# A change to a kernel

A Trainium2 kernel in Tile. Each change is traced through the code before it is run; then its result is given, and at the end why.

## The inputs

From the reference program:

~~~python
D_MODEL = 1024
BATCH = 1
SEQ = 1024
DEPTH = 1
GRID_W = 64
CTX_LEN = 256
N_MIXERS = 2
M_HEADS = 4
M_DV = D_MODEL // M_HEADS
M_DK = M_DV // 2
M_CHUNK = 128
M_PROJ = 2 * M_HEADS * M_DK + 2 * M_HEADS * M_DV + 4 * M_HEADS
F_GROUPS = 8
F_GROUP_DIM = D_MODEL // F_GROUPS
FFN_DIM = 2816
CONV_W = 3
EPS = 1e-6
kernel_name = "hybrid_mlstm_fourier_dit_block"
_drawn_inputs = setup_inputs
def setup_inputs(seed: int = 0) -> dict:
    key = jax.random.key(seed)
    ks = jax.random.split(key, 24)
    D, F = D_MODEL, FFN_DIM
    NA = (DEPTH + N_MIXERS - 1) // N_MIXERS
    NB = DEPTH // N_MIXERS
    nrm = jax.random.normal
    x = nrm(ks[0], (BATCH, SEQ, D), jnp.float32)
    c = nrm(ks[1], (BATCH, D), jnp.float32)
    ctx = nrm(ks[2], (BATCH, CTX_LEN, D), jnp.float32)
    c_ctx = nrm(ks[3], (D,), jnp.float32)
    ada_w = nrm(ks[4], (DEPTH, D, 6 * D), jnp.float32) * D ** -0.5
    ada_b = 0.02 * nrm(ks[5], (DEPTH, 6 * D), jnp.float32)
    pre_mix_g = 1.0 + 0.05 * nrm(ks[6], (DEPTH, D), jnp.float32)
    post_mix_g = 1.0 + 0.05 * nrm(ks[7], (DEPTH, D), jnp.float32)
    pre_ffn_g = 1.0 + 0.05 * nrm(ks[8], (DEPTH, D), jnp.float32)
    post_ffn_g = 1.0 + 0.05 * nrm(ks[9], (DEPTH, D), jnp.float32)
    ffn_up_w = nrm(ks[10], (DEPTH, D, 2 * F), jnp.float32) * D ** -0.5
    ffn_conv_w = nrm(ks[11], (DEPTH, CONV_W, F), jnp.float32) * CONV_W ** -0.5
    ffn_conv_b = 0.02 * nrm(ks[12], (DEPTH, F), jnp.float32)
    ffn_down_w = nrm(ks[13], (DEPTH, F, D), jnp.float32) * F ** -0.5
    m_in_w = nrm(ks[14], (NA, D, M_PROJ), jnp.float32) * D ** -0.5
    lin_b = 0.02 * nrm(ks[15], (NA, M_PROJ - 4 * M_HEADS), jnp.float32)
    f_base = jnp.linspace(3.0, 6.0, M_HEADS, dtype=jnp.float32)
    gn = 0.1 * nrm(ks[16], (NA, 4, M_HEADS), jnp.float32)
    gate_b = gn + jnp.stack([jnp.zeros_like(f_base), f_base, jnp.zeros_like(f_base), f_base])[None]
    m_in_b = jnp.concatenate([lin_b, gate_b.reshape(NA, 4 * M_HEADS)], axis=-1)
    m_norm_g = 1.0 + 0.05 * nrm(ks[17], (NA, M_HEADS * M_DV), jnp.float32)
    m_out_w = nrm(ks[18], (NA, M_HEADS * M_DV, D), jnp.float32) * (M_HEADS * M_DV) ** -0.5
    f_out_w = nrm(ks[19], (NB, D, D), jnp.float32) * D ** -0.5
    f_out_b = 0.02 * nrm(ks[20], (NB, D), jnp.float32)
    return {"x": x, "c": c, "ctx": ctx, "c_ctx": c_ctx,
            "ada_w": ada_w, "ada_b": ada_b,
            "pre_mix_g": pre_mix_g, "post_mix_g": post_mix_g,
            "pre_ffn_g": pre_ffn_g, "post_ffn_g": post_ffn_g,
            "ffn_up_w": ffn_up_w, "ffn_conv_w": ffn_conv_w, "ffn_conv_b": ffn_conv_b,
            "ffn_down_w": ffn_down_w,
            "m_in_w": m_in_w, "m_in_b": m_in_b, "m_norm_g": m_norm_g, "m_out_w": m_out_w,
            "f_out_w": f_out_w, "f_out_b": f_out_b}
def setup_inputs(seed=0):
    import zlib
    import numpy as np
    out = dict(_drawn_inputs(seed))
    spreads = {}
    factors = {'ffn_conv_b': 7.751}
    for name, (base, spread) in spreads.items():
        noise = np.random.default_rng([zlib.crc32(name.encode()), seed]).standard_normal(out[name].shape)
        drawn = base * np.exp(spread * noise) if base else spread * noise
        out[name] = __import__('jax').numpy.asarray(drawn.astype(out[name].dtype))
    for name, factor in factors.items():
        out[name] = (out[name] * factor).astype(out[name].dtype)
    return out
~~~

## The kernel

This version passes the check below. Parts that the changes do not touch are left out, as marked.

~~~python
from contextlib import ExitStack
import concourse.bass as bass
import concourse.tile as tile
from concourse import bass_utils, mybir
from concourse.masks import make_identity
from concourse._compat import with_exitstack
F32 = mybir.dt.float32
F32R = mybir.dt.float32r
AF = mybir.ActivationFunctionType
ALU = mybir.AluOpType
AX = mybir.AxisListType
P = 128
D = 1024
T = 1024
TC = 256
H = 4
DK = 128
DV = 256
VA = DV + 2
F = 2816
KT = D // P
NF = F // P
NCH = T // P
NJ = NCH + 2
GW = 64
EPS = 1e-6
NEG = -1.0e30
U_Q, U_K, U_O = 0, 4, 8
U_V = 16
U_OUT = U_V + 6
U_UP = U_OUT + 8
U_DN = U_UP + 2 * NF
N_UNITS = U_DN + NF
C_ADAB = 0
C_QB, C_KB, C_OB = 48, 52, 56
C_NG = 64
C_PREMIX, C_POSTMIX, C_PREFFN, C_POSTFFN = 72, 80, 88, 96
C_CW = 104
C_CB = C_CW + 3 * NF
N_COLS = C_CB + NF
@with_exitstack
def kernel_body(
# ... lines 43 to 53 stand in the diff
):
# ... lines 55 to 61 stand in the diff
    PS = psum.tile([P, 8, 512], F32, name="PS")
    O_QKV = (0, 4884)
    O_CB = O_QKV[1] + 4884
# ... lines 65 to 77 stand in the diff
    make_identity(nc, ident)
    ones = const.tile([P, 1], F32, name="ones")
    dve.memset(ones, 1.0)
    mhalf = const.tile([P, 4], F32, name="mhalf")
    dve.memset(mhalf, -0.5)
    cols = const.tile([P, N_COLS], F32, name="cols")
    nc.sync.dma_start(cols, cols_in)
    mask = const.tile([P, 2, P], F32, name="mask")
    dve.memset(mask, 0.0)
    pool.affine_select(mask[:, 0], mask[:, 0], pattern=[[1, P]], compare_op=ALU.is_ge,
                       fill=NEG, base=0, channel_multiplier=-1)
    pool.affine_select(mask[:, 1], mask[:, 1], pattern=[[-1, P]], compare_op=ALU.is_ge,
                       fill=NEG, base=0, channel_multiplier=1)
    qkb = const.tile([P, 4], F32, name="qkb")
    KS = DK ** -0.5
    dve.tensor_scalar(qkb, cols[:, C_KB:C_KB + 4], KS, None, op0=ALU.mult)
    A1 = const.tile([P, 2, KT], F32, name="A1")
    B1 = const.tile([P, 2, KT], F32, name="B1")
    A2 = const.tile([P, KT], F32, name="A2")
    B2 = const.tile([P, KT], F32, name="B2")
# ... lines 98 to 124 stand in the diff
        pe.matmul(o, lh, rl, start=False, stop=False)
        pe.matmul(o, ll, rh, start=False, stop=last)
    def mtile_k(bank, un, kt, t0, n, first, last):
        hi, lo = un
        mm3(PS[:, bank, :n],
            (hi[:, kt * P:(kt + 1) * P], lo[:, kt * P:(kt + 1) * P]),
            (xT(kt, 0, t0, n), xT(kt, 1, t0, n)), first, last)
    def q_ap(h, t0, n):
        o = O_QKV[h % 2]
        return a(o + t0, n)
    def k_ap(h, t0, n):
        o = O_QKV[h % 2] + 1024
        return a(o + t0, n)
    def v_ap(h):
        o = O_QKV[h % 2] + 2304
        return a(o, NJ * VA).rearrange("p (c v) -> p c v", v=VA)
    def evac_q(h, bank, t0, n):
# ... lines 142 to 169 stand in the diff
        s = accs[:, 0:1] if which == 0 else accs[:, 2:3]
        t = accs[:, 1:2] if which == 0 else accs[:, 3:4]
        ada_unit(2 * kt, which, s)
        ada_unit(2 * kt + 1, which, t)
        dve.scalar_tensor_tensor(s, s, cols[:, C_ADAB + 2 * kt:C_ADAB + 2 * kt + 1], ones,
# ... lines 175 to 206 stand in the diff
        return acc_i[0]
    B_TR, B_S, B_NUM, B_DC = 3, 4, 5, 7
    GT = const.tile([P, NJ, 16], F32, name="GT")
# ... lines 210 to 216 stand in the diff
    def v_chunk(h, vu, n, c):
        bank = acc_bank()
        for kt in range(KT):
            (hi, lo), o = vu[kt]
            mm3(PS[:, bank, :n],
                (xT(kt, 0, c * P, P), xT(kt, 1, c * P, P)),
                (hi[:, o:o + n], lo[:, o:o + n]), kt == 0, kt == KT - 1)
        dve.tensor_tensor(v_ap(h)[:, c, 0:DV], PS[:, bank, :DV], vb[:, :DV], op=ALU.add)
        if h == 0:
            j = c - 8 if c >= 8 else c + 2
            dve.tensor_tensor(GT[:, j], PS[:, bank, DV:272], vb[:, DV:272], op=ALU.add)
    def load_vb(h):
        nc.sync.dma_start(vb[:, :DV], vbias_in[:, h * DV:(h + 1) * DV].broadcast_to([P, DV]))
# ... lines 230 to 248 stand in the diff
            if not rest:
                return
            u = rest.pop(0)
            i = u - 16
            ada_unit(u, 0, accs[:, 4 + i:5 + i])
            if not rest:
                b = cols[:, C_ADAB + 16:C_ADAB + 48]
                r = accs[:, 4:36]
                dve.tensor_tensor(r, r, b, op=ALU.add)
                dve.tensor_copy(B2, accs[:, 4:12])
                dve.scalar_tensor_tensor(A2, accs[:, 12:20], 1.0, cols[:, C_PREFFN:C_PREFFN + KT],
# ... lines 260 to 275 stand in the diff
    a_t = const.tile([P, P], F32, name="a_t")
    def g4(t):
        return t.rearrange("p (d r) -> p d r", d=2)[:, :, :40].rearrange("p d (h j) -> p d h j", h=4)
    gtmp = [O_BC + i * P for i in range(14)]
    cum = a(gtmp[0], 2 * P).rearrange("p (d t) -> p d t", d=2)
    dve.tensor_scalar(cum, mask, 1.0, None, op0=ALU.add)
    dve.tensor_scalar(cum, cum, 0.0, None, op0=ALU.max)
    LI, FF, E1, LF, BB, ML, MM, CMR, CMT, Z1, Z2 = [a(o, P) for o in gtmp[2:13]]
    for t in (LI, FF, u_t):
        dve.memset(t, 0.0)
    for t, o in ((LI, 0), (FF, 4)):
        g = g4(t)
        dve.tensor_copy(g[:, 0], GT[:, :, o:o + 4].rearrange("p j h -> p h j"))
        dve.tensor_copy(g[:, 1, :, 0:2], GT[:, 1::-1, 8 + o:12 + o].rearrange("p j h -> p h j"))
        dve.tensor_copy(g[:, 1, :, 2:], GT[:, 9:1:-1, 8 + o:12 + o].rearrange("p j h -> p h j"))
    dve.scalar_tensor_tensor(E1, FF, -1.0, FF, op0=ALU.mult, op1=ALU.min)
    act.activation(E1, E1, AF.Exp)
    act.activation(E1, E1, AF.Ln, bias=1.0)
    dve.scalar_tensor_tensor(LF, FF, 0.0, E1, op0=ALU.min, op1=ALU.subtract)
    gb = PS[:, B_TR]
    for d in range(2):
        pe.matmul(gb[:, d * 64:(d + 1) * 64], cum[:, d], LF[:, d * 64:(d + 1) * 64], start=True, stop=True)
    pe.matmul(gb[:, 128:256], ones.broadcast_to([P, P]), LF, start=True, stop=True)
    dve.tensor_copy(BB, gb[:, 0:128])
    dve.tensor_copy(Z1, gb[:, 128:256])
    dve.tensor_tensor(u_t, LI, BB, op=ALU.subtract)
    pe.transpose(gb[:, 0:128], u_t, ident)
# ... lines 303 to 309 left out
    pe.transpose(gb[:, 0:128], CMR, ident)
    pe.matmul(gb[:, 128:256], cml.broadcast_to([P, P]), ident, start=True, stop=True)
    dve.tensor_copy(CMT, gb[:, 0:128])
    dve.tensor_copy(E1, gb[:, 128:256])
    dve.tensor_scalar(g4(E1)[:, :, :, 0], g4(E1)[:, :, :, 0], 0.0, None, op0=ALU.max)
    dve.memset(LF, 0.0)
    dve.memset(g4(LF)[:, :, :, 0], NEG)
    dve.tensor_copy(g4(LF)[:, 0, :, 1:], g4(Z1)[:, 0, :, :9])
    dve.tensor_copy(g4(LF)[:, 1, :, 1:], g4(Z1)[:, 1, :, :9])
    dve.tensor_tensor_scan(ML, LF, E1, 0.0, op0=ALU.add, op1=ALU.max)
    dve.memset(MM, 0.0)
    for d in range(2):
        dve.tensor_tensor(g4(MM)[:, d, :, 1:], g4(ML)[:, d, :, :9], g4(Z1)[:, d, :, :9], op=ALU.add)
    dve.tensor_tensor(a_t, MM, ML, op=ALU.subtract)
    dve.tensor_tensor(ws_t, u_t, ML, op=ALU.subtract)
    dve.tensor_tensor(CMT, CMT, MM, op=ALU.max)
    dve.tensor_tensor(Z1, MM, CMT, op=ALU.subtract)
    dve.scalar_tensor_tensor(fl_t, BB, -1.0, CMT, op0=ALU.mult, op1=ALU.subtract)
    act.activation(a_t, a_t, AF.Exp)
    act.activation(ws_t, ws_t, AF.Exp)
    act.activation(fl_t, fl_t, AF.Exp)
    act.activation(Z1, Z1, AF.Exp)
    pe.transpose(gb[:, 0:128], CMT, ident)
    pe.transpose(gb[:, 128:256], Z1, ident)
    mw = a(O_BC + 2048, 2 * P)
# ... lines 335 to 343 stand in the diff
            c = j + 8 if j < 2 else j - 2
        else:
            c = 9 - j
        ctr[0] += 1
        kp = wk(1024 + (ctr[0] % 3) * P, P)
        col = 64 * d + 10 * h + j
        pe.transpose(PS[:, B_TR, :P], k_ap(h, c * P, P), ident)
        act.activation(kp, PS[:, B_TR, :P], AF.Copy, scale=ws_t[:, col:col + 1])
        pe.matmul(PS[:, B_DC, :257], kp, v_ap(h)[:, c, :257], start=True, stop=True)
        if src is None:
            dve.tensor_copy(dst, PS[:, B_DC, :257])
        else:
            dve.scalar_tensor_tensor(dst, src, a_t[:, col:col + 1], PS[:, B_DC, :257],
                                     op0=ALU.mult, op1=ALU.add)
    def cb(i):
        return a(O_CB + i * VA, 257)
    def cf(i):
        return a(O_CF + (i % 2) * VA, 257)
    bci = [0]
    def mlstm(h):
        bc = []
        for half in range(2):
            o = O_BC + (bci[0] % 2) * 2048
            bci[0] += 1
            t = a(o, 2048).rearrange("p (d j m t) -> p d j m t", d=2, j=4, m=2)
            bc.append(t)
        def load_bc(half):
            t = bc[half]
            for d in range(2):
                j0 = (2 + 4 * half) if d == 0 else (6 - 4 * half)
                r0 = 64 * d + 10 * h + j0
# ... lines 375 to 386 stand in the diff
        for j in range(2, 9):
            i = 9 - j
            state_step(h, 1, j, cb(i), cb(i - 1))
        state_step(h, 0, 0, None, cf(0))
        state_step(h, 0, 1, cf(0), cf(1))
        load_bc(1)
        for i in range(NCH):
            half, sl = i // 4, i % 4
            t = bc[half]
            slots = (sl, 3 - sl)
            cst = (cf(i + 1), cb(i))
            E = wk((i % 2) * 512, 256).rearrange("p (d t) -> p d t", d=2)
            sT = wk((i % 2) * 512 + 256, 256).rearrange("p (d t) -> p d t", d=2)
            colj = (10 * h + 2 + i, 64 + 10 * h + 9 - i)
            pe.matmul(PS[:, B_S, :P], k_ap(h, i * P, P), q_ap(h, i * P, P), start=True, stop=True)
            for d in range(2):
                act.activation(E[:, d], t[:, d, slots[d], 0], AF.Exp, bias=u_t[:, colj[d]:colj[d] + 1])
            dve.tensor_tensor(sT, E, PS[:, B_S:B_S + 1, :P].broadcast_to([P, 2, P]), op=ALU.mult)
            for d in range(2):
                pe.matmul(PS[:, B_NUM + d, :257], t[:, d, slots[d], 1], cst[d], start=True, stop=False)
            for d in range(2):
                pe.matmul(PS[:, B_NUM + d, :257], sT[:, d], v_ap(h)[:, i, :257], start=False, stop=True)
            if i < NCH - 1:
                state_step(h, 0, 2 + i, cf(i + 1), cf(i))
            den = PS[:, B_NUM:B_NUM + 2, 256]
            r = st[:, 32 + 4 * (i % 2):34 + 4 * (i % 2)]
            step = colj[1] - colj[0]
# ... lines 414 to 463 stand in the diff
        for c in range(2):
            for j in range(4):
                ct = 4 * c + j
# ... lines 467 to 569 stand in the diff
        return aTs[f][:, lo]
    pair = [0]
    def ffn_up(f):
        bg = (pair[0] % 4) * 2
        pair[0] += 1
        for s, b in ((0, bg), (1, bg + 1)):
            hi, lo = unit(w[U_UP + 2 * f + s])
            for kt in range(KT):
                mm3(PS[:, b], (hi[:, kt * P:(kt + 1) * P], lo[:, kt * P:(kt + 1) * P]),
                    (x2(kt, 0), x2(kt, 1)), kt == 0, kt == KT - 1)
        gc = FB[:, f % 2]
        cw = [cols[:, C_CW + t * NF + f:C_CW + t * NF + f + 1] for t in range(3)]
        act.activation(gc, PS[:, bg], AF.Identity, scale=cw[1], bias=cols[:, C_CB + f:C_CB + f + 1])
        g3 = PS[:, bg].rearrange("p (r t) -> p r t", t=GW)
        c3 = gc.rearrange("p (r t) -> p r t", t=GW)
        dve.scalar_tensor_tensor(c3[:, :, 1:], g3[:, :, :GW - 1], cw[0], c3[:, :, 1:], op0=ALU.mult, op1=ALU.add)
        dve.scalar_tensor_tensor(c3[:, :, :GW - 1], g3[:, :, 1:], cw[2], c3[:, :, :GW - 1], op0=ALU.mult, op1=ALU.add)
        act.activation(gc, gc, AF.Silu)
        af = FB[:, 2 + f % 2]
        dve.tensor_tensor(af, gc, PS[:, bg + 1], op=ALU.mult)
        split(aT(f, 0), aT(f, 1), af)
    for half in range(2):
# ... lines 592 to 608 stand in the diff
    wi = g["m_in_w"][0]
    bi = g["m_in_b"][0]
    def col(v):
        return v.reshape(-1, P).T
    def mt(m):
        return m.reshape(KT, P, P).transpose(1, 0, 2).reshape(P, KT * P)
    units = []
    for base, n in ((0, 4), (512, 4), (2048, 8)):
        for i in range(n):
            units.append(mt(wi[:, base + i * P:base + (i + 1) * P]))
    for h in range(1, H):
        for hf in range(2):
            m = wi[hf * 512:(hf + 1) * 512, 1024 + h * DV:1024 + (h + 1) * DV]
            units.append(m.reshape(4, P, DV).transpose(1, 0, 2).reshape(P, 1024))
    def ku(m):
        return m.reshape(2, P, 512).transpose(1, 0, 2).reshape(P, 1024)
    wo = g["m_out_w"][0]
    for ch in range(2):
        for k in range(4):
            units.append(ku(wo[k * 256:(k + 1) * 256, ch * 512:(ch + 1) * 512]))
    up = g["ffn_up_w"][0]
    for f in range(NF):
        units.append(mt(up[:, F + f * P:F + (f + 1) * P]))
        units.append(mt(up[:, f * P:(f + 1) * P]))
    dn = g["ffn_down_w"][0]
    for ch in range(2):
# ... lines 635 to 640 stand in the diff
    for i, (k0, k1) in enumerate(((0, 3), (3, 6), (6, 8))):
        wv0[i, :, :(k1 - k0) * 272] = wv[k0:k1].transpose(1, 0, 2).reshape(P, -1)
    aw = g["ada_w"][0].T.reshape(6, KT, P, D)
    ab = g["ada_b"][0].reshape(6, KT, P)
    order = []
    for kt in range(KT):
        order += [(1, kt), (0, kt)]
    for part in (3, 4, 2, 5):
        order += [(part, kt) for kt in range(KT)]
    ada = np.stack([aw[p_, k] for p_, k in order])
    adab = np.stack([ab[p_, k] for p_, k in order], axis=1)
    cw = g["ffn_conv_w"][0]
    cols = np.concatenate(
        [adab, col(bi[0:512]), col(bi[512:1024]), col(bi[2048:3072]), col(g["m_norm_g"][0]),
         col(g["pre_mix_g"][0]), col(g["post_mix_g"][0]), col(g["pre_ffn_g"][0]), col(g["post_ffn_g"][0]),
# ... lines 656 to 666 stand in the diff
    import concourse.tile as _tile
    from concourse import mybir as _mybir
    from concourse.bass_utils import run_bass_kernel_spmd as _run
    packed = _pack(inputs)
    nc = _bacc.Bacc("TRN2", target_bir_lowering=False, num_devices=1)
    arrays, args = {}, []
    for name in _ARGS:
        v = _np.ascontiguousarray(packed[name])
        arrays[f"in_{name}_dram"] = v
        args.append(nc.dram_tensor(f"in_{name}_dram", v.shape, _mybir.dt.from_np(v.dtype), kind="ExternalInput").ap())
    args.append(nc.dram_tensor("out_0_dram", (T, D), F32, kind="ExternalOutput").ap())
    with _tile.TileContext(nc) as tc:
        kernel_body(tc, *args)
    r = _run(nc, [arrays], core_ids=[0])
    got = r.results[0]["out_0_dram"]
    return got.reshape(1, T, D)
~~~

## The check

Each version is built for the chip and then run in the instruction-level simulator with its race detector on. The run must end, and the outputs must be finite and agree with the reference within bounds. A version can fail by a data race, a semaphore race, a deadlock, NaN or inf, wrong values, a read of memory that it has not written, or a refusal by the build. The simulator fills memory that was never written with NaN and refuses most reads of bytes that still belong to an earlier tile. Tile gives a tile its slot at its first write; tiles of one tag take their slots in the order in which the code first writes them, while other ready work may be reordered; a deadlock over slots is found when the kernel is built.

## Change 1, to the kernel above

~~~diff
--- before.py
+++ after.py
@@ -43,11 +43,15 @@
     ctx: ExitStack,
     tc: tile.TileContext,
     x: bass.AP,
+    x_perm: bass.AP,
+    xT_in: bass.AP,
     ctx_in: bass.AP,
+    ctxT_in: bass.AP,
     crow: bass.AP,
     ada: bass.AP,
     cols_in: bass.AP,
     vbias_in: bass.AP,
+    wp0: bass.AP,
     wv0: bass.AP,
     w: bass.AP,
     out: bass.AP,
@@ -55,7 +59,7 @@
     nc = tc.nc
     pe, act, dve, pool = nc.tensor, nc.scalar, nc.vector, nc.gpsimd
     const = ctx.enter_context(tc.tile_pool(name="const", bufs=1))
-    wraw = ctx.enter_context(tc.tile_pool(name="wraw", bufs=4))
+    wraw = ctx.enter_context(tc.tile_pool(name="wraw", bufs=3))
     whl = ctx.enter_context(tc.tile_pool(name="whl", bufs=3))
     psum = ctx.enter_context(tc.tile_pool(name="psum", bufs=1, space=bass.MemoryType.PSUM))
     dram = ctx.enter_context(tc.tile_pool(name="dram", bufs=1, space=bass.MemoryType.DRAM))
@@ -65,13 +69,14 @@
     O_CF = O_CB + NCH * VA
     O_BC = O_CF + 2 * VA
     O_WK = O_BC + 2 * 2048
-    N_MIX = O_WK + 3328
+    N_MIX = O_WK + 4736
     mixer = ExitStack()
-    xpool = ExitStack()
+    left = ExitStack()
     MIX = mixer.enter_context(
         tc.tile_pool(name="mix", bufs=1, side="right", reuse_waits="tile")).tile([P, N_MIX], F32, name="MIX")
-    XT = xpool.enter_context(
-        tc.tile_pool(name="xt", bufs=1, side="left", reuse_waits="tile")).tile([P, KT * 2560], F32R, name="XT")
+    lpool = left.enter_context(tc.tile_pool(name="lpool", bufs=1, side="left", reuse_waits="tile"))
+    XT = [lpool.tile([P, KT, 2, 512], F32R, name=f"XT{i}", tag=f"half{i}") for i in range(2)]
+    XTC = lpool.tile([P, KT, 2, 256], F32R, name="XTC", tag="ctx")
     def a(off, n):
         return MIX[:, off:off + n]
     ident = const.tile([P, P], F32, name="ident")
@@ -98,27 +103,29 @@
     G12 = const.tile([P, 2, KT], F32, name="G12")
     accs = const.tile([P, 64], F32, name="accs")
     st = const.tile([P, 64], F32, name="st")
-    hsp = dram.tile([T, D], F32, name="hsp")
+    hsp = dram.tile([2, D, 512], F32, name="hsp")
     osp = dram.tile([KT, 2, P, 512], F32, name="osp")
-    x1sp = dram.tile([T, D], F32, name="x1sp")
+    x1sp = dram.tile([2, 4, P, D], F32, name="x1sp")
+    x2sp = dram.tile([2, D, 512], F32, name="x2sp")
     mwsp = dram.tile([P, 2 * P], F32, name="mwsp")
     def load_raw(src, n=1024):
         raw = wraw.tile([P, 1024], F32, name="raw")
         nc.sync.dma_start(raw[:, :n], src)
         return raw
-    def unit(src, n=1024):
+    def unit(src, n=1024, eng=dve):
         raw = load_raw(src, n)
         hi = whl.tile([P, 1024], F32R, name="whi")
         lo = whl.tile([P, 1024], F32R, name="wlo")
         act.copy(hi[:, :n], raw[:, :n])
-        dve.tensor_tensor(lo[:, :n], raw[:, :n], hi.bitcast(F32)[:, :n], op=ALU.subtract)
+        eng.tensor_tensor(lo[:, :n], raw[:, :n], hi.bitcast(F32)[:, :n], op=ALU.subtract)
         return hi, lo
     def xT(kt, lo, t0, n):
-        o = kt * 2560 + lo * 1280 + t0
-        return XT[:, o:o + n]
-    def split(dst_hi, dst_lo, src):
+        if t0 >= T:
+            return XTC[:, kt, lo, t0 - T:t0 - T + n]
+        return XT[t0 // 512][:, kt, lo, t0 % 512:t0 % 512 + n]
+    def split(dst_hi, dst_lo, src, eng=dve):
         act.copy(dst_hi, src)
-        dve.tensor_tensor(dst_lo, src, dst_hi.bitcast(F32), op=ALU.subtract)
+        eng.tensor_tensor(dst_lo, src, dst_hi.bitcast(F32), op=ALU.subtract)
     def mm3(o, lhs, rhs, first, last):
         (lh, ll), (rh, rl) = lhs, rhs
         pe.matmul(o, lh, rh, start=first, stop=False)
@@ -142,28 +149,45 @@
         act.activation(q_ap(h, t0, n), PS[:, bank, :n], AF.Identity, bias=cols[:, C_QB + h:C_QB + h + 1])
     def evac_k(h, bank, t0, n):
         act.activation(k_ap(h, t0, n), PS[:, bank, :n], AF.Identity, bias=qkb[:, h:h + 1], scale=KS)
-    O_SILX = O_WK + 2304
+    O_V0 = O_QKV[0] + 2304
     O_V1 = O_QKV[1] + 2304
-    O_SILC = O_V1 + 1024
-    O_XN = O_CB
-    sil = [a(O_SILX, 1024), a(O_SILC, 1024)]
+    sil = [a(O_WK + 3712, 1024), a(O_V1, 1024)]
+    RS = a(O_WK, T + TC)
+    crow_sb = [a(O_QKV[0] + i * 1024, 1024)[0:1] for i in range(2)]
+    onesrow = const.tile([1, P], F32, name="onesrow")
+    dve.memset(onesrow, 1.0)
     for i in range(2):
-        nc.sync.dma_start(sil[i], crow[i:i + 1].broadcast_to([P, 1024]))
-    for i in range(2):
-        act.activation(sil[i], sil[i], AF.Silu)
-    def xn(i):
-        return a(O_XN + i * 1024, 1024)
+        nc.sync.dma_start(crow_sb[i], crow[i:i + 1])
+        act.activation(crow_sb[i], crow_sb[i], AF.Silu)
+    def bcast_sil(i, bank):
+        for c in range(2):
+            sl = slice(c * 512, (c + 1) * 512)
+            pe.matmul(PS[:, bank + c], onesrow, crow_sb[i][:, sl], start=True, stop=True)
+            act.copy(sil[i][:, sl], PS[:, bank + c])
+    bcast_sil(0, 4)
+    bcast_sil(1, 4)
     def rstd_of(dst, ssum, n, width=1):
         dve.tensor_scalar(dst, ssum, 1.0 / n, EPS, op0=ALU.mult, op1=ALU.add)
         pool.tensor_tensor(dst, dst, mhalf[:, :width], op=ALU.pow)
-    junk_p = O_V1
-    def norm_tile(slot, src, s):
-        nc.sync.dma_start(xn(slot), src)
-        act.activation(a(junk_p, 1024), xn(slot), AF.Square, accum_out=st[:, s:s + 1])
-        rstd_of(st[:, s:s + 1], st[:, s:s + 1], D)
-        dve.tensor_scalar(xn(slot), xn(slot), st[:, s:s + 1], None, op0=ALU.mult)
+    def stat(i, src):
+        xs = a(x_slots[i], 1024)
+        nc.sync.dma_start(xs, src)
+        act.activation(xs, xs, AF.Square, accum_out=st[:, i:i + 1])
+        rstd_of(st[:, i:i + 1], st[:, i:i + 1], D)
+    def stat_rows(s0, n, bank):
+        for i in range(n):
+            pe.matmul(PS[:, bank, i * P:(i + 1) * P], st[:, s0 + i:s0 + i + 1].broadcast_to([P, P]), ident,
+                      start=True, stop=True)
+        act.copy(RS[:, s0 * P:(s0 + n) * P], PS[:, bank, :n * P])
+    ada_i = [0]
+    ada_slots = []
     def ada_unit(u, which, dst):
-        raw = load_raw(ada[u])
+        if ada_slots:
+            ada_i[0] += 1
+            raw = a(ada_slots[ada_i[0] % len(ada_slots)], 1024)
+            nc.sync.dma_start(raw, ada[u])
+        else:
+            raw = load_raw(ada[u])
         dve.scalar_tensor_tensor(raw, raw, 1.0, sil[which], op0=ALU.mult, op1=ALU.mult,
                                  accum_out=dst)
     def ada_mix(kt, which):
@@ -175,32 +199,46 @@
                                  op0=ALU.add, op1=ALU.add)
         dve.tensor_tensor(A1[:, which, kt:kt + 1], s, cols[:, C_PREMIX + kt:C_PREMIX + kt + 1], op=ALU.mult)
         dve.tensor_tensor(B1[:, which, kt:kt + 1], t, cols[:, C_ADAB + 2 * kt + 1:C_ADAB + 2 * kt + 2], op=ALU.add)
-    for i in range(NCH):
-        norm_tile(i, x[i * P:(i + 1) * P, :], i)
-    def make_xT(kt, which, half, bank, tmp):
-        n, t0, base = (512, half * 512, half * 4) if which == 0 else (256, 1024, 0)
-        for j in range(n // P):
-            pe.transpose(PS[:, bank, j * P:(j + 1) * P], xn(base + j)[:, kt * P:(kt + 1) * P], ident)
-        tm = a(tmp, n)
-        act.activation(tm, PS[:, bank, :n], AF.Identity, scale=A1[:, which, kt:kt + 1], bias=B1[:, which, kt:kt + 1])
-        split(xT(kt, 0, t0, n), xT(kt, 1, t0, n), tm)
-    first_units = []
+    xs_i = [0]
+    def make_xT(kt, which, t0, n, src, slots):
+        xs_i[0] += 1
+        xt = a(slots[xs_i[0] % len(slots)], n)
+        nc.sync.dma_start(xt, src)
+        dve.scalar_tensor_tensor(xt, xt, A1[:, which, kt:kt + 1], RS[:, t0:t0 + n], op0=ALU.mult, op1=ALU.mult)
+        tm = a(O_WK + T + TC + (xs_i[0] % 2) * 512, n)
+        act.activation(tm, xt, AF.Identity, bias=B1[:, which, kt:kt + 1])
+        split(xT(kt, 0, t0, n), xT(kt, 1, t0, n), tm, pool)
+    oi = [0]
+    def evac_o(ft, off=3712):
+        def f(bank, t0, n):
+            oi[0] += 1
+            ob = a(O_WK + off + (oi[0] % 2) * 512, 512)
+            act.activation(ob.rearrange("p (q c r) -> p c q r", q=4, c=4),
+                           PS[:, bank].rearrange("p (c q r) -> p c q r", c=4, q=4),
+                           AF.Identity, bias=cols[:, C_OB + ft:C_OB + ft + 1])
+            act.dma_start(osp[ft, t0 // 512], ob)
+        return f
+    x_slots = [O_CB, O_CB + 1024, O_WK + 2688, O_WK + 1408,
+               O_CB, O_CB + 1024, O_BC, O_BC + 1024, O_BC + 2048, O_BC + 3072]
+    ada_slots[:] = [O_BC, O_BC + 1024, O_BC + 2048, O_BC + 3072]
+    ada_mix(0, 0)
+    for i in range(4):
+        stat(i, x[i * P:(i + 1) * P, :])
+    stat_rows(0, 4, 7)
     for kt in range(KT):
-        ada_mix(kt, 0)
-        if kt < 3:
-            first_units.append(unit(w[(U_Q, U_K, U_Q + 1)[kt]]))
-        for half in range(2):
-            make_xT(kt, 0, half, 6 + half, O_V1 + half * 512)
-        if kt < 2:
-            continue
-        for kk in ([0, 1, 2] if kt == 2 else [kt]):
-            for ui in range(3):
-                for half in range(2):
-                    mtile_k(2 * ui + half, first_units[ui], kk, half * 512, 512, kk == 0, kk == KT - 1)
-    for half in range(2):
-        evac_q(0, half, half * 512, 512)
-        evac_k(0, 2 + half, half * 512, 512)
-        evac_q(1, 4 + half, half * 512, 512)
+        if kt:
+            ada_mix(kt, 0)
+        make_xT(kt, 0, 0, 512, xT_in[kt, :, 0:512], [O_V0 + i * 512 for i in range(3)])
+        hi, lo = unit(wp0[kt])
+        for m in range(8):
+            mm3(PS[:, m], (hi[:, m * P:(m + 1) * P], lo[:, m * P:(m + 1) * P]),
+                (xT(kt, 0, 0, 512), xT(kt, 1, 0, 512)), kt == 0, kt == KT - 1)
+    evac_q(0, 0, 0, 512)
+    evac_k(0, 1, 0, 512)
+    evac_q(1, 2, 0, 512)
+    evac_k(1, 3, 0, 512)
+    for m in range(4):
+        evac_o(m, 2688)(4 + m, 0, 512)
     acc_i = [0]
     def acc_bank():
         acc_i[0] = (acc_i[0] + 1) % 3
@@ -210,7 +248,7 @@
     vb = const.tile([P, 272], F32, name="vb")
     def v_units(h):
         if h == 0:
-            us = [unit(wv0[0][:, :816], 816), unit(wv0[1][:, :816], 816), unit(wv0[2][:, :544], 544)]
+            us = [unit(wv0[0][:, :816], 816), unit(wv0[1][:, :816], 816, pool), unit(wv0[2][:, :544], 544, pool)]
             return [(us[kt // 3], (kt % 3) * 272) for kt in range(KT)], 272
         us = [unit(w[U_V + 2 * (h - 1)]), unit(w[U_V + 2 * (h - 1) + 1])]
         return [(us[kt // 4], (kt % 4) * 256) for kt in range(KT)], 256
@@ -230,19 +268,6 @@
         if h == 0:
             nc.sync.dma_start(vb[:, DV:272], vbias_in[:, D:D + 16].broadcast_to([P, 16]))
         dve.memset(v_ap(h)[:, :, DV:VA], 1.0)
-    load_vb(0)
-    vu0, nv0 = v_units(0)
-    for c in range(4):
-        v_chunk(0, vu0, nv0, c)
-    for i in range(2):
-        norm_tile(i, ctx_in[i * P:(i + 1) * P, :], 8 + i)
-    for c in range(4, NCH):
-        v_chunk(0, vu0, nv0, c)
-    for kt in range(KT):
-        ada_mix(kt, 1)
-        make_xT(kt, 1, 0, 6 + kt % 2, O_V1 + (kt % 2) * 512)
-    for c in (8, 9):
-        v_chunk(0, vu0, nv0, c)
     rest = list(range(16, 48))
     def ada_rest(n):
         for _ in range(n):
@@ -260,16 +285,48 @@
                                          op0=ALU.add, op1=ALU.mult)
                 dve.tensor_tensor(G12[:, 0], accs[:, 20:28], cols[:, C_POSTMIX:C_POSTMIX + KT], op=ALU.mult)
                 dve.tensor_tensor(G12[:, 1], accs[:, 28:36], cols[:, C_POSTFFN:C_POSTFFN + KT], op=ALU.mult)
-    def mtile(idx, evac, blocks):
-        un = unit(w[idx])
+    def mtile(idx, evac, blocks, eng=dve):
+        un = unit(w[idx], 1024, eng)
         for t0, n in blocks:
             bank = acc_bank()
             for kt in range(KT):
                 mtile_k(bank, un, kt, t0, n, kt == 0, kt == KT - 1)
             evac(bank, t0, n)
     LAT = [(0, 512), (512, 512)]
+    LAT0 = [(0, 512)]
+    LAT1 = [(512, 512)]
+    YT, HS = [], []
     CTX = [(1024, 256)]
-    mtile(U_K, lambda b, t0, n: evac_k(0, b, t0, n), CTX)
+    load_vb(0)
+    vu0, nv0 = v_units(0)
+    for i in range(4, 8):
+        stat(i, x[i * P:(i + 1) * P, :])
+    for c in range(4):
+        v_chunk(0, vu0, nv0, c)
+    stat_rows(4, 4, B_TR)
+    v1_slots = [O_V1 + 1024 + i * 512 for i in range(3)]
+    for kt in range(KT):
+        make_xT(kt, 0, 512, 512, xT_in[kt, :, 512:1024], v1_slots)
+    mtile(U_O + 4, evac_o(4, 2688), LAT0, pool)
+    mtile(U_O + 5, evac_o(5, 2688), LAT0, pool)
+    mtile(U_O + 6, evac_o(6, 2688), LAT0, pool)
+    mtile(U_O + 7, evac_o(7, 2688), LAT0, pool)
+    for i in range(2):
+        stat(8 + i, ctx_in[i * P:(i + 1) * P, :])
+    for c in range(4, NCH):
+        v_chunk(0, vu0, nv0, c)
+    stat_rows(8, 2, B_TR)
+    mtile(U_Q, lambda b, t0, n: evac_q(0, b, t0, n), LAT1, pool)
+    pass
+    for kt in range(KT):
+        pass
+        ada_mix(kt, 1)
+        make_xT(kt, 1, 1024, 256, ctxT_in[kt], v1_slots)
+    vu0, nv0 = v_units(0)
+    for c in (8, 9):
+        v_chunk(0, vu0, nv0, c)
+    mtile(U_K, lambda b, t0, n: evac_k(0, b, t0, n), LAT1 + CTX, pool)
+    ada_slots.clear()
     u_t = const.tile([P, P], F32, name="u_t")
     ws_t = const.tile([P, P], F32, name="ws_t")
     fl_t = const.tile([P, P], F32, name="fl_t")
@@ -335,9 +392,12 @@
     dve.tensor_scalar(mw[:, 0:128], gb[:, 0:128], -1.0, None, op0=ALU.mult)
     dve.tensor_copy(mw[:, 128:256], gb[:, 128:256])
     pool.dma_start(mwsp, mw)
-    hss = const.tile([P, NCH, H], F32, name="hss")
+    hss = const.tile([P, H, NCH], F32, name="hss")
     def wk(o, n):
         return a(O_WK + o, n)
+    def hbuf(g):
+        return wk(1408 + (g % 5) * 256, 256)
+    HT = wk(2688, 1024).rearrange("p (b c r) -> p b c r", b=8, c=4)
     ctr = [0]
     def state_step(h, d, j, src, dst):
         if d == 0:
@@ -375,12 +435,12 @@
                 src = mwsp[r0:r0 + 4].rearrange("(o r) m -> o (r m)", o=1).broadcast_to([P, 1024])
                 nc.sync.dma_start(t[:, d].rearrange("p j m t -> p (j m t)"), src)
             for d in range(2):
-                pool.tensor_tensor(t[:, d, :, 0], t[:, d, :, 0],
+                dve.tensor_tensor(t[:, d, :, 0], t[:, d, :, 0],
                                    mask[:, d:d + 1].broadcast_to([P, 4, P]), op=ALU.add)
                 qv = q_ap(h, half * 512, 512).rearrange("p (c t) -> p c t", c=4)
                 if d == 1:
                     qv = qv[:, ::-1]
-                pool.tensor_tensor(t[:, d, :, 1], t[:, d, :, 1], qv, op=ALU.mult)
+                dve.tensor_tensor(t[:, d, :, 1], t[:, d, :, 1], qv, op=ALU.mult)
         load_bc(0)
         state_step(h, 1, 0, None, cf(0))
         state_step(h, 1, 1, cf(0), cb(7))
@@ -414,50 +474,65 @@
             dve.tensor_tensor(r, den, fl_t[:, colj[0]:colj[1] + 1:step], op=ALU.max)
             dve.scalar_tensor_tensor(r, den, -1.0, r, op0=ALU.mult, op1=ALU.max)
             dve.reciprocal(r, r)
-            hb = wk(1408 + (i % 3) * 256, 256)
+            hb = hbuf(h * NCH + i)
             act.activation(hb, PS[:, B_NUM, :256], AF.Copy, scale=r[:, 0:1])
             dve.scalar_tensor_tensor(hb, PS[:, B_NUM + 1, :256], r[:, 1:2], hb, op0=ALU.mult, op1=ALU.add)
-            act.activation(E.rearrange("p d t -> p (d t)"), hb, AF.Square, accum_out=hss[:, i, h:h + 1])
-            pool.dma_start(hsp[i * P:(i + 1) * P, h * DV:(h + 1) * DV], hb)
-    oi = [0]
-    def evac_o(ft):
-        def f(bank, t0, n):
-            oi[0] += 1
-            ob = wk(2304 + (oi[0] % 2) * 512, 512)
-            act.activation(ob, PS[:, bank], AF.Identity, bias=cols[:, C_OB + ft:C_OB + ft + 1])
-            pool.dma_start(osp[ft, t0 // 512], ob)
-        return f
+            act.activation(E.rearrange("p d t -> p (d t)"), hb, AF.Square, accum_out=hss[:, h, i:i + 1])
+            if sl == 3:
+                s = hss[:, h, i - 3:i + 1]
+                rstd_of(s, s, DV, 4)
+                for c in range(4):
+                    hb = hbuf(h * NCH + i - 3 + c)
+                    dve.tensor_scalar(hb, hb, s[:, c:c + 1], None, op0=ALU.mult)
+                    dve.transpose(HT[:, :, c], hb)
+            if sl == 3:
+                for q in range(4):
+                    dst = hsp[half, h * DV:(h + 1) * DV, q * P:(q + 1) * P]
+                    act.dma_start(dst.rearrange("(b f) t -> f b t", f=32),
+                                   HT[q * 32:(q + 1) * 32].rearrange("p b c r -> p b (c r)"))
     def proj(h):
         if h > 1:
             mtile(U_Q + h, lambda b, t0, n: evac_q(h, b, t0, n), LAT)
-            ada_rest(2)
-        mtile(U_K + h, lambda b, t0, n: evac_k(h, b, t0, n), LAT + CTX)
-        ada_rest(8)
+        else:
+            mtile(U_Q + h, lambda b, t0, n: evac_q(h, b, t0, n), LAT1)
+        ada_rest(2 if h > 1 else 0)
+        mtile(U_K + h, lambda b, t0, n: evac_k(h, b, t0, n), (LAT if h > 1 else LAT1) + CTX)
+        ada_rest(2)
         load_vb(h)
         vu, nv = v_units(h)
         for c in range(10):
             v_chunk(h, vu, nv, c)
-            ada_rest(3)
+            ada_rest(1)
     for h in range(H):
         mlstm(h)
         if h < H - 1:
             proj(h + 1)
         else:
+            YT.append(lpool.tile([P, KT, 2, 512], F32R, name="YT0", tag="half0"))
+            HS.append(lpool.tile([P, 2, 2, 2, 512], F32, name="HS", tag="ctx"))
             for ft in range(KT):
-                mtile(U_O + ft, evac_o(ft), LAT)
+                mtile(U_O + ft, evac_o(ft), LAT1)
+    def yT(half, ft, lo):
+        return YT[half][:, ft, lo]
+    def make_yT(half):
+        for f2 in range(KT // 2):
+            hn, sg = HS[0][:, f2 % 2, 0], HS[0][:, f2 % 2, 1]
+            nc.sync.dma_start(hn, hsp[half, f2 * 256:(f2 + 1) * 256].rearrange("(e p) t -> p e t", p=P))
+            nc.sync.dma_start(sg, osp[2 * f2:2 * f2 + 2, half].rearrange("e p t -> p e t"))
+            act.activation(sg, sg, AF.Sigmoid)
+            for e in range(2):
+                ft = 2 * f2 + e
+                dve.scalar_tensor_tensor(hn[:, e], hn[:, e], cols[:, C_NG + ft:C_NG + ft + 1], sg[:, e],
+                                         op0=ALU.mult, op1=ALU.mult)
+                split(yT(half, ft, 0), yT(half, ft, 1), hn[:, e])
+    make_yT(0)
+    YT.append(lpool.tile([P, KT, 2, 512], F32R, name="YT1", tag="half1"))
     mixer.close()
-    xpool.close()
-    mout = ExitStack()
-    ypool = mout.enter_context(tc.tile_pool(name="ypool", bufs=1, side="left", reuse_waits="tile"))
-    YT = ypool.tile([P, 2 * KT * 1024], F32R, name="YT")
-    HN = ypool.tile([P, 4, 512], F32, name="HN")
-    SG = ypool.tile([P, 2, 512], F32, name="SG")
-    YF = ypool.tile([P, 2, 512], F32, name="YF")
-    G1 = ypool.tile([P, D], F32, name="G1")
     fpool = ctx.enter_context(tc.tile_pool(name="fpool", bufs=1, side="right", reuse_waits="tile"))
     YB = fpool.tile([P, 4, D], F32, name="YB")
     XL = fpool.tile([P, 2, D], F32, name="XL")
     FB = fpool.tile([P, 4, 512], F32, name="FB")
+    G1 = fpool.tile([P, D], F32, name="G1")
     G2 = fpool.tile([P, D], F32, name="G2")
     X2 = fpool.tile([P, KT * 1024], F32R, name="X2")
     for g, o in ((0, G1), (1, G2)):
@@ -467,103 +542,84 @@
                 pe.matmul(PS[:, 4 + c, j * P:(j + 1) * P], G12[:, g, ct:ct + 1].broadcast_to([P, P]), ident,
                           start=True, stop=True)
             act.copy(o[:, c * 512:(c + 1) * 512], PS[:, 4 + c])
-    def yT(half, ft, lo):
-        o = half * 8192 + ft * 1024 + lo * 512
-        return YT[:, o:o + 512]
     def yb(i):
         return YB[:, i]
-    hrs = const.tile([P, NCH, H], F32, name="hrs")
-    sg_i = [0]
-    def make_yT(half):
-        for q in range(4):
-            i = half * 4 + q
-            rstd_of(hrs[:, i], hss[:, i], DV, 4)
-        for fh in range(2):
-            tiles = []
-            for q in range(4):
-                i = half * 4 + q
-                t = HN[:, q]
-                nc.sync.dma_start(t, hsp[i * P:(i + 1) * P, fh * 512:(fh + 1) * 512])
-                for hh in range(2):
-                    h = fh * 2 + hh
-                    dve.tensor_scalar(t[:, hh * DV:(hh + 1) * DV], t[:, hh * DV:(hh + 1) * DV],
-                                      hrs[:, i, h:h + 1], None, op0=ALU.mult)
-                tiles.append(t)
-            for f4 in range(4):
-                ft = fh * 4 + f4
-                sg_i[0] += 1
-                sg = SG[:, sg_i[0] % 2]
-                nc.sync.dma_start(sg, osp[ft, half])
-                act.activation(sg, sg, AF.Sigmoid)
-                bank = 4 + sg_i[0] % 4
+    def out_gemm(units, nk, lhs, ss, grow, finish, last=False):
+        nu = nk // 2
+        def block(un, k0, q, ch):
+            hi, lo = un
+            for kk in range(2):
+                k = k0 + kk
+                mm3(PS[:, 4 * ch + q], (lhs(k, 0)[:, q * P:(q + 1) * P], lhs(k, 1)[:, q * P:(q + 1) * P]),
+                    (hi[:, kk * 512:(kk + 1) * 512], lo[:, kk * 512:(kk + 1) * 512]), k == 0, k == nk - 1)
+        for ch in range(2):
+            tail = 3 if (last and ch == 1) else 0
+            for u in range(nu - tail):
+                un = unit(w[units + ch * nu + u])
                 for q in range(4):
-                    pe.transpose(PS[:, bank, q * P:(q + 1) * P], tiles[q][:, f4 * P:(f4 + 1) * P], ident)
-                yf = YF[:, sg_i[0] % 2]
-                dve.scalar_tensor_tensor(yf, PS[:, bank], cols[:, C_NG + ft:C_NG + ft + 1], sg,
-                                         op0=ALU.mult, op1=ALU.mult)
-                split(yT(half, ft, 0), yT(half, ft, 1), yf)
-    def out_gemm(units, nk, kper, lhs, ss, after):
-        for ch in range(2):
-            for k0 in range(0, nk, kper):
-                hi, lo = unit(w[units + (ch * nk + k0) // kper])
-                for kk in range(kper):
-                    k = k0 + kk
-                    for q in range(4):
-                        mm3(PS[:, 4 * ch + q],
-                            (lhs(k, 0)[:, q * P:(q + 1) * P], lhs(k, 1)[:, q * P:(q + 1) * P]),
-                            (hi[:, kk * 512:(kk + 1) * 512], lo[:, kk * 512:(kk + 1) * 512]),
-                            k == 0, k == nk - 1)
+                    block(un, 2 * u, q, ch)
+            if tail:
+                uns = [unit(w[units + ch * nu + u]) for u in range(nu - tail, nu)]
+                for q in range(4):
+                    for i, un in enumerate(uns):
+                        block(un, 2 * (nu - tail + i), q, ch)
+                    finish(q)
+            elif ch == 1:
+                for q in range(4):
+                    finish(q)
             if ch == 0:
                 for q in range(4):
                     act.activation(yb(q)[:, 512:], PS[:, q], AF.Square, accum_out=ss[:, q:q + 1])
-                    dve.tensor_copy(yb(q)[:, :512], PS[:, q])
-            after(ch)
-    def post_norm(ss, grow, res, finish):
-        for q in range(4):
-            xl = XL[:, q % 2]
-            nc.sync.dma_start(xl, res(q))
-            act.activation(yb(q)[:, 512:], PS[:, 4 + q], AF.Square, accum_out=ss[:, 4 + q:5 + q])
-            s = ss[:, q:q + 1]
-            dve.tensor_tensor(s, s, ss[:, 4 + q:5 + q], op=ALU.add)
-            rstd_of(s, s, D)
-            dve.scalar_tensor_tensor(yb(q)[:, 512:], PS[:, 4 + q], s, grow[:, 512:], op0=ALU.mult, op1=ALU.mult)
-            dve.scalar_tensor_tensor(yb(q)[:, :512], yb(q)[:, :512], s, grow[:, :512], op0=ALU.mult, op1=ALU.mult)
-            dve.tensor_tensor(yb(q), yb(q), xl, op=ALU.add)
-            finish(q)
+                    dve.tensor_scalar(ss[:, q:q + 1], ss[:, q:q + 1], D * EPS, None, op0=ALU.add)
+                    dve.tensor_tensor(yb(q)[:, :512], PS[:, q], grow[:, :512], op=ALU.mult)
+    def post_norm(q, ss, grow, res):
+        xl = XL[:, q % 2]
+        res(xl)
+        act.activation(yb(q)[:, 512:], PS[:, 4 + q], AF.Square, accum_out=ss[:, 4 + q:5 + q])
+        s = ss[:, 4 + q:5 + q]
+        dve.tensor_scalar(s, s, ss[:, q:q + 1], 1.0 / D, op0=ALU.add, op1=ALU.mult)
+        pool.tensor_tensor(s, s, mhalf[:, 0:1], op=ALU.pow)
+        dve.scalar_tensor_tensor(yb(q)[:, 512:], PS[:, 4 + q], s, grow[:, 512:], op0=ALU.mult, op1=ALU.mult)
+        dve.scalar_tensor_tensor(yb(q)[:, :512], yb(q)[:, :512], s, xl[:, :512], op0=ALU.mult, op1=ALU.add)
+        dve.tensor_tensor(yb(q)[:, 512:], yb(q)[:, 512:], xl[:, 512:], op=ALU.add)
     ss_m = const.tile([P, 8], F32, name="ss_m")
     rs2 = const.tile([P, NCH], F32, name="rs2")
     def x2(kt, lo):
         o = kt * 1024 + lo * 512
         return X2[:, o:o + 512]
-    def scale_rows(q, i):
-        dve.tensor_scalar(yb(q), yb(q), rs2[:, i:i + 1], None, op0=ALU.mult)
-    def make_xT2():
-        for kt in range(KT):
-            bank = 4 + kt % 4
-            for q in range(4):
-                pe.transpose(PS[:, bank, q * P:(q + 1) * P], yb(q)[:, kt * P:(kt + 1) * P], ident)
-            tm = FB[:, kt % 2]
-            act.activation(tm, PS[:, bank], AF.Identity, scale=A2[:, kt:kt + 1], bias=B2[:, kt:kt + 1])
-            split(x2(kt, 0), x2(kt, 1), tm)
+    def make_xT2(half):
+        for k2 in range(KT // 2):
+            t = FB[:, 2 * (k2 % 2):2 * (k2 % 2) + 2]
+            nc.sync.dma_start(t, x2sp[half, k2 * 256:(k2 + 1) * 256].rearrange("(e p) t -> p e t", p=P))
+            for e in range(2):
+                kt = 2 * k2 + e
+                act.activation(t[:, e], t[:, e], AF.Identity, scale=A2[:, kt:kt + 1], bias=B2[:, kt:kt + 1])
+                split(x2(kt, 0), x2(kt, 1), t[:, e], pool if half == 0 else dve)
+    stage = []
     def mixer_out(half):
         def finish(q):
+            if not stage:
+                stage.append(lpool.tile([P, 32, 4, 32], F32, name="TS", tag="half0"))
+            TS = stage[0]
+            post_norm(q, ss_m, G1, lambda t: nc.sync.dma_start(t, x_perm[half, q]))
             i = half * 4 + q
-            pool.dma_start(x1sp[i * P:(i + 1) * P], yb(q))
-            act.activation(FB[:, 2:4].rearrange("p a b -> p (a b)"), yb(q), AF.Square, accum_out=rs2[:, i:i + 1])
+            pool.dma_start(x1sp[half, q], yb(q))
+            xn = HS[0][:, q % 2].rearrange("p a b t -> p (a b t)")[:, :1024]
+            act.activation(xn, yb(q), AF.Square, accum_out=rs2[:, i:i + 1])
             rstd_of(rs2[:, i:i + 1], rs2[:, i:i + 1], D)
-            if half == 0:
-                scale_rows(q, i)
-        def after(ch):
-            if ch == 1:
-                post_norm(ss_m, G1, lambda q: x[(half * 4 + q) * P:(half * 4 + q + 1) * P], finish)
-                if half == 0:
-                    make_xT2()
-        out_gemm(U_OUT, KT, 2, lambda k, lo: yT(half, k, lo), ss_m, after)
-    make_yT(0)
+            act.activation(xn, yb(q), AF.Copy, scale=rs2[:, i:i + 1])
+            dve.transpose(TS[:, :, q], xn)
+            if q == 3:
+                for c in range(4):
+                    dst = x2sp[half, :, c * P:(c + 1) * P]
+                    act.dma_start(dst.rearrange("(b f) t -> f b t", f=32),
+                                  TS[c * 32:(c + 1) * 32].rearrange("p b q r -> p b (q r)"))
+        out_gemm(U_OUT, KT, lambda k, lo: yT(half, k, lo), ss_m, G1, finish)
     make_yT(1)
     mixer_out(0)
+    make_xT2(0)
     mixer_out(1)
-    mout.close()
+    left.close()
     apool = ctx.enter_context(tc.tile_pool(name="apool", bufs=1, side="left", reuse_waits="tile"))
     aTs = [apool.tile([P, 2, 512], F32R, name=f"aT{f}") for f in range(NF)]
     def aT(f, lo):
@@ -592,17 +648,15 @@
         for f in range(NF):
             ffn_up(f)
         if half == 0:
-            for q in range(4):
-                nc.sync.dma_start(yb(q), x1sp[(4 + q) * P:(5 + q) * P])
-                scale_rows(q, 4 + q)
-            make_xT2()
+            make_xT2(1)
         def finish(q, half=half):
             i = half * 4 + q
+            def res(t):
+                for k in range(4):
+                    nc.sync.dma_start(t[k * 32:(k + 1) * 32], x1sp[half, k, q * 32:(q + 1) * 32])
+            post_norm(q, ss_m, G2, res)
             pool.dma_start(out[i * P:(i + 1) * P], yb(q))
-        def after(ch, half=half, finish=finish):
-            if ch == 1:
-                post_norm(ss_m, G2, lambda q: x1sp[(half * 4 + q) * P:(half * 4 + q + 1) * P], finish)
-        out_gemm(U_DN, NF, 2, aT, ss_m, after)
+        out_gemm(U_DN, NF, aT, ss_m, G2, finish, last=half == 1)
 def _pack(inp):
     import numpy as np
     g = {k: np.asarray(v) for k, v in inp.items()}
@@ -635,6 +689,8 @@
         for k in range(NF // 2):
             units.append(ku(dn[k * 256:(k + 1) * 256, ch * 512:(ch + 1) * 512]))
     w = np.stack(units)
+    wp0 = np.concatenate([wi[:, 0:128], wi[:, 512:640], wi[:, 128:256], wi[:, 640:768], wi[:, 2048:2560]],
+                         axis=1).reshape(KT, P, 1024)
     wv = np.concatenate([wi[:, 1024:1024 + DV], wi[:, 3072:3088]], axis=1)
     wv = wv.reshape(KT, P, 272)
     wv0 = np.zeros((3, P, 816), np.float32)
@@ -656,11 +712,14 @@
          col(cw[0]), col(cw[1]), col(cw[2]), col(g["ffn_conv_b"][0])], axis=1)
     vbias = np.concatenate([bi[1024:2048], bi[3072:3088]])[None]
     return {
-        "x": g["x"][0], "ctx_in": g["ctx"][0],
+        "x": g["x"][0],
+        "x_perm": g["x"][0].reshape(2, 4, 4, 32, D).transpose(0, 2, 1, 3, 4).reshape(2, 4, P, D),
+        "xT_in": g["x"][0].T.reshape(KT, P, T),
+        "ctx_in": g["ctx"][0], "ctxT_in": g["ctx"][0].T.reshape(KT, P, TC),
         "crow": np.stack([g["c"][0], g["c_ctx"]]),
-        "ada": ada, "cols_in": cols, "vbias_in": vbias, "wv0": wv0, "w": w,
+        "ada": ada, "cols_in": cols, "vbias_in": vbias, "wp0": wp0, "wv0": wv0, "w": w,
     }
-_ARGS = ["x", "ctx_in", "crow", "ada", "cols_in", "vbias_in", "wv0", "w"]
+_ARGS = ["x", "x_perm", "xT_in", "ctx_in", "ctxT_in", "crow", "ada", "cols_in", "vbias_in", "wp0", "wv0", "w"]
 def kernel(**inputs):
     import numpy as _np
     import concourse.bacc as _bacc
~~~

### Trace

1. The diff, hunk by hunk.
- Arguments: `x_perm`, `xT_in`, `ctxT_in`, `wp0` added. `_pack` and `_ARGS` gain the same names in the same order.
- Pools: `wraw` goes from 4 to 3 bufs; `whl` stays at `bufs=3`. `N_MIX` grows by 1408 floats. `XT` becomes `lpool` tiles with tags `half0`, `half1`, `ctx`.
- DRAM scratch: `hsp`, `x1sp`, `x2sp` reshaped or added.
- `unit`, `split`: an `eng` argument, sometimes `pool`.
- Prologue: `stat`, `stat_rows` (banks 7 and 3), `bcast_sil` (banks 4, 5), `make_xT` from transposed DRAM input, the eight-bank `wp0` loop.
- Value projection of head 0: chunks 0..3, then other work, then chunks 4..7, then a reload for 8 and 9.
- `mlstm`: `hbuf` of 5 slots, `HT`, block transposes, `act.dma_start`.
- `proj`: fewer `ada_rest` units.
- Tail: `YT`, `HS`, `TS` by tag; `out_gemm`, `post_norm`, `make_xT2`, FFN `finish`.

2. Space. MIX: O_WK = 9768 + 2064 + 516 + 4096 = 16444, so N_MIX = 21180 floats, 84720 B. `lpool` is 2 × 32768 + 16384 = 81920 B. `wraw` is 12288 B and `whl` is 3 × 2 × 4096 = 24576 B. Printed constants: 3108 B up to `st`, then 512 (`onesrow`), 640, 1088, 2048, 128 and 64, giving 7588 B. The sum is 211092 B. The Trainium skill's SBUF page gives about 208 KiB (212992 B) usable, so roughly 1900 B remain for padding and the unprinted `cml`. The printed lines fit, narrowly. In the tail, `fpool` is 73728 B, under the MIX it replaces; with `apool` (90112 B) the total is about 208 KB, which also fits.

3. Prologue overlaps in MIX. `sil[0]` is WK+3712..4736, `RS` WK+0..1280, the `tm` slots WK+1280..2304, `evac_o(.., 2688)` WK+2688..3712. `sil[1]` is 7188..8212 and `v1_slots` begin at 8212. `x_slots` and `ada_slots` share O_BC, and slot 3 crosses the `tm` range, but all are slices of one tile, so their accesses are ordered by overlap. `crow_sb` uses 0..2048 and is read before `evac_q(0, ...)` writes there. Closed.

4. Is the `wp0` loop right? Columns are q0, k0, q1, k1, o0..o3, evacuated from banks 0, 1, 2, 3, 4..7 in that order. Each bank opens with `kt == 0` and closes at kt = 7, and nothing else in the loop touches PSUM. `stat_rows(0, 4, 7)` is issued before bank 7's `start`. Closed.

5. Pool operands. `split(..., tm, pool)` and `unit(..., pool)` use SBUF operands only, so the rule that GpSimd cannot reach PSUM is kept.

6. The split of head 0's value chunks. The lines are `vu0, nv0 = v_units(0)`, then `for c in range(4): v_chunk(0, vu0, nv0, c)`, then `mtile(U_O + 4, evac_o(4, 2688), LAT0, pool)` through `U_O + 7`, then `for c in range(4, NCH): v_chunk(0, vu0, nv0, c)`. How many `whl` slots are live across the four `mtile` calls?
`v_units(0)` makes three units, so three `whi` and three `wlo` tiles. With `bufs=3` these fill every slot of each tag. Each `v_chunk` walks kt = 0..7 with `us[kt // 3]`, reading all three. Chunks 4..7 read them through the same `vu0`; the reload `vu0, nv0 = v_units(0)` stands only later, before chunks 8 and 9. So no `whi` slot is released before the matmuls of chunk 7.
`mtile(U_O + 4, ...)` calls `unit`, whose `act.copy(hi[:, :n], raw[:, :n])` is the first write of a fourth `whi`. It must wait for a `vu0` slot, hence for chunk 7.

7. Can chunks 4..7 simply be scheduled ahead of the stalled `mtile` calls? Ready work may be reordered, so the question is whether chunk 4 is free of them. The test is the bank rotation `acc_i[0] = (acc_i[0] + 1) % 3`, starting from 0. The `wp0` loop does not call `acc_bank`.
- Chunks 0, 1, 2, 3: banks 1, 2, 0, 1.
- U_O+4, +5, +6, +7, one LAT0 block each: banks 2, 0, 1, 2.
- Chunks 4, 5, 6, 7: banks 0, 1, 2, 0.
Chunk 4's first matmul writes bank 0 after U_O+5 wrote it and `evac_o(5, 2688)` read it. These are accesses to the same bytes of `PS`, kept in code order by Tile. So chunk 4 needs U_O+5 complete. Likewise chunk 5 needs U_O+6 (bank 1), and chunk 6 needs U_O+7 (bank 2).

8. The circle. The U_O+5 matmuls need its `whi`. That tile is first written after U_O+4's, which needs a slot from `vu0`. The `vu0` slots are released after chunks 4..7. Chunk 4 needs the U_O+5 evacuation. Nothing outside the ring can free a slot: the tags are fixed at three buffers and `vu0` is not reloaded at that point. The old code ran chunks 0..9 with no `unit` call between them, so its three units were used up without interruption. This cycle holds on every schedule.

9. Does the next stretch share it? `mtile(U_Q, ..., LAT1, pool)` comes after chunk 7, and the following `v_units(0)` gives chunks 8 and 9 fresh tiles. No second circle there.

10. Tags in `lpool`. `YT0` follows `XT0`, whose last reads are in `proj(3)`; the final `mtile(U_O + ft, evac_o(ft), LAT1)` reads only `XT[1]`. `HS` follows `XTC`. `TS` follows `YT0`: with `last=False`, the first `finish` comes after every matmul on `yT(0, ...)`. No cycle.

11. Token order. HT[q*32+f, b, c, r] holds token c*128+q*32+r and goes to column q*128+c*32+r. The `evac_o` rearrange and `x_perm` use that same order. `TS` stores back in natural order, and FFN `finish` reads `x1sp[half, k, q*32:(q+1)*32]`, which is token q*128+k*32+r. Consistent.

12. `hbuf` keeps four live chunks in five slots. `rest` has 32 units, and the three `proj` calls ask for 12 + 14 + 14 = 40, so `A2`, `B2`, `G12` are written, and `sil[0]` is done with before `evac_o` at offset 3712 reuses it. Closed.

13. Weighing. Space is tight but adds up to a fit, and the data permutations agree. The one fault found is the slot cycle of steps 6 to 8, certain on any order: four output-gate units are requested while all three `whl` slots hold value weights still needed by chunks 4..7, and those chunks wait through banks 0, 1 and 2 on the very units that cannot get a slot. The forecast is a deadlock over slots, reported when the kernel is built.

Verdict before the run: it deadlocks (chance of passing: 4 in 100).

### Result

The version deadlocked.

~~~text
DeadlockException: Deadlock detected!
Tile raw_780 (needed by I-781, InstDMACopy from kernel.py::113) is waiting for a slot of tag 'raw' (without tag= or offset=, a tile's tag is its name) of pool 'wraw' (bufs=3); all of that tag's slots are held by raw_684, raw_716, raw_748.
Tile whi_686 (needed by I-688, InstTensorCopy from kernel.py::119) is waiting for a slot of tag 'whi' (without tag= or offset=, a tile's tag is its name) of pool 'whl' (bufs=3); all of that tag's slots are held by whi_503, whi_509, whi_515.
Tile HS_3390 (needed by I-3648, InstDMACopy from kernel.py::521) is waiting for a slot of tag 'ctx' of pool 'lpool' (bufs=1); all of that tag's slots are held by XTC_79.
If the tiles on a line above must be live at the same time, raise bufs= for their tag or give some of them another tag.
  line 737, in kernel: with _tile.TileContext(nc) as tc:
~~~

## Trying a fix

Steps 6 to 8 found it: `whi_503`, `whi_509`, `whi_515` are the three `vu0` units and `whi_686` is U_O+4's; `raw_780` and `HS_3390` queue behind. Chunks 4..7 need their own `v_units(0)`, as chunks 8 and 9 have, which keeps the interleaving.

~~~diff
--- before.py
+++ after.py
@@ -314,4 +314,5 @@
     for i in range(2):
         stat(8 + i, ctx_in[i * P:(i + 1) * P, :])
+    vu0, nv0 = v_units(0)
     for c in range(4, NCH):
         v_chunk(0, vu0, nv0, c)
~~~

The first `vu0` tiles now end with chunk 3, so the four `U_O` units can take slots, and the reloaded three wait only for earlier work. No bytes are added and at most three `whi` tiles are needed together. Three more unit loads reread `wv0`, which nothing writes. The remaining risk is a second fault in the large change that the deadlock hid, such as a token order or an overlap in the tail. Chance of passing: 85 in 100.

The patched version passed the check.

The run confirms that the reload lets the build order the program and that the outputs pass; the patched version was not run on a chip. The patch cures the fault and keeps the four output-gate units between chunks 3 and 4. It costs one more load and split of the three value units, now fetched three times. Placing the four `mtile` calls after chunk 7 would also break the ring, but lose that interleaving.

## Why change 1 failed

The deciding rule is that a tile takes its slot at its first write and holds it until its last use. The check's description gives the first write, and the build message shows the three value units still holding their slots. Before the change, no `unit` call stood between head 0's first and last `v_chunk`, so its three units filled `whl` without blocking any unit that those chunks needed.

On a chip. The build stops while the instructions are being ordered, so no program exists and nothing reaches a chip.

The trace in hindsight. The forecast was right. Steps 6 to 8 decided it; recounted, the slots and the banks stand, and the passing run agrees. The trace did not name the `raw` tag, which the message lists too: its three slots are held by the loads of U_O+4, U_O+5 and U_O+6, and `raw_780` is U_O+7's. `HS_3390` waiting on `XTC_79` was a consequence, as step 10 found no cycle there and the patched version builds. Step 2 rested on padding and the unprinted size of `cml`; the patched version adds no tile storage and passed, so the space does fit. The same run found no fault in what steps 3, 4, 5, 9, 11 and 12 cover, though it tested none of them alone.

To carry over. When calls that write new tiles of a rotating tag come to stand between two uses of tiles already held from that tag, count the tiles still to be read against `bufs`, and check whether anything, such as a shared PSUM bank, makes the later uses wait for the new tiles.
